# A change to a kernel

A Trainium2 kernel in raw Bass. Each change is traced through the code before it is run; then its result is given, and at the end why.

## The inputs

From the reference program:

~~~python
D_MODEL = 1024
BATCH = 1
SEQ = 256
DEPTH = 1
DEC_BATCH = 8
DEC_SEQ = 1
PAST_LEN = 1024
PAGE_SIZE = 128
H_A = 8
DH_A = 64
Q_BLOCK = 128
FORGET_BIAS = 7.0
H_B = 4
DK_B = 64
DV_B = 128
GLA_RANK = 16
GLA_TAU = 16.0
GLA_CHUNK = 64
N_EXPERTS = 32
TOP_K = 4
D_FF = 1024
SWIGLU_LIMIT = 7.0
SWIGLU_ALPHA = 1.702
MOE_BLOCK = 128
RMS_EPS = 1e-6
W_A = H_A * DH_A
WK_B = H_B * DK_B
WV_B = H_B * DV_B
IN_SIZES = (W_A, W_A, W_A, H_A, WK_B, WK_B, WV_B, WV_B, GLA_RANK, D_MODEL, D_MODEL)
D_IN = sum(IN_SIZES)
kernel_name = "fox_gla_parallel_moe_adaln_step"
_drawn_inputs = setup_inputs
def setup_inputs(seed: int = 0) -> dict:
    key = jax.random.key(seed)
    ks = jax.random.split(key, 40)
    n_pages = PAST_LEN // PAGE_SIZE
    n_phys = (DEC_BATCH * n_pages * 5) // 4
    f32 = jnp.float32
    def nrm(k, shape, scale):
        return jax.random.normal(k, shape, f32) * scale
    L = DEPTH
    d = D_MODEL
    inputs = {
        "x_prompt": nrm(ks[0], (BATCH, SEQ, d), 1.0),
        "x_sample": nrm(ks[1], (DEC_BATCH, DEC_SEQ, d), 1.0),
        "c_prompt": nrm(ks[2], (BATCH, d), 1.0),
        "c_sample": nrm(ks[3], (DEC_BATCH, d), 1.0),
        "cache_k": nrm(ks[4], (L, n_phys, PAGE_SIZE, H_A, DH_A), 1.0),
        "cache_v": nrm(ks[5], (L, n_phys, PAGE_SIZE, H_A, DH_A), 1.0),
        "cache_logf": jax.nn.log_sigmoid(FORGET_BIAS + nrm(ks[6], (L, n_phys, PAGE_SIZE, H_A), 1.0)),
        "state_gla": nrm(ks[7], (L, DEC_BATCH, H_B, DK_B, DV_B), 0.5),
        "page_table": jax.random.permutation(ks[8], n_phys)[:DEC_BATCH * n_pages]
                          .reshape(DEC_BATCH, n_pages).astype(jnp.int32),
        "g_mix": 1.0 + nrm(ks[9], (L, d), 0.01),
        "g_ffn": 1.0 + nrm(ks[10], (L, d), 0.01),
        "g_final": 1.0 + nrm(ks[11], (d,), 0.01),
        "w_ada": nrm(ks[12], (L, d, 6 * d), 0.5 * d ** -0.5),
        "b_ada": nrm(ks[13], (L, 6 * d), 0.01),
        "w_in": nrm(ks[14], (L, d, D_IN), d ** -0.5),
        "b_f": FORGET_BIAS + nrm(ks[15], (L, H_A), 0.5),
        "w_alpha": nrm(ks[16], (L, GLA_RANK, WK_B), GLA_RANK ** -0.5),
        "b_alpha": nrm(ks[17], (L, WK_B), 0.5),
        "g_gla": 1.0 + nrm(ks[18], (L, WV_B), 0.01),
        "w_branch": nrm(ks[19], (L, W_A + WV_B, d), W_A ** -0.5),
        "w_o": nrm(ks[20], (L, d, d), d ** -0.5),
        "w_router": nrm(ks[21], (L, d, N_EXPERTS), d ** -0.5),
        "b_router": nrm(ks[22], (L, N_EXPERTS), 0.01),
        "w_gu": nrm(ks[23], (L, N_EXPERTS, d, 2 * D_FF), d ** -0.5),
        "b_gu": nrm(ks[24], (L, N_EXPERTS, 2 * D_FF), 0.01),
        "w_d": nrm(ks[25], (L, N_EXPERTS, D_FF, d), D_FF ** -0.5),
        "b_d": nrm(ks[26], (L, N_EXPERTS, d), 0.01),
    }
    return inputs
def setup_inputs(seed=0):
    import zlib
    import numpy as np
    out = dict(_drawn_inputs(seed))
    spreads = {}
    factors = {'cache_k': 6.706,
     'cache_v': 5.467,
     'cache_logf': 200.0,
     'g_mix': 3.969,
     'g_ffn': 13.88,
     'g_final': 187.055,
     'g_gla': 30.05,
     'b_router': 24.821,
     'b_gu': 100.561,
     'b_d': 200.0}
    for name, (base, spread) in spreads.items():
        noise = np.random.default_rng([zlib.crc32(name.encode()), seed]).standard_normal(out[name].shape)
        drawn = base * np.exp(spread * noise) if base else spread * noise
        out[name] = __import__('jax').numpy.asarray(drawn.astype(out[name].dtype))
    for name, factor in factors.items():
        out[name] = (out[name] * factor).astype(out[name].dtype)
    return out
~~~

## The kernel

This version passes the check below. Parts that the changes do not touch are left out, as marked.

~~~python
from contextlib import ExitStack
import concourse.bass as bass
import numpy as np
from concourse import mybir
F32 = mybir.dt.float32
I32 = mybir.dt.int32
U32 = mybir.dt.uint32
ALU = mybir.AluOpType
ACT = mybir.ActivationFunctionType
AX_X = mybir.AxisListType.X
P = 128
D = 1024
KT = D // P
TP = 256
NS = 8
T = TP + NS
HA, DH = 8, 64
WA = HA * DH
HB, DK, DV = 4, 64, 128
# ... lines 20 to 51 left out
def decoder_step(nc, x_prompt, x_sample, c_prompt, c_sample, cache_k, cache_v, cache_logf, state_gla,
# ... lines 53 to 56 left out
    with ExitStack() as ctx:
        def sb(name, shape, dt=F32):
            return ctx.enter_context(nc.sbuf_tensor(name, shape, dt))
        def sem(name):
            return ctx.enter_context(nc.semaphore(name))
        ps = ctx.enter_context(nc.psum_tensor("ps", [P, 8, 512], F32))
        ring = sb("ring", [P, SLOTS, SLOT])
        ident = sb("ident", [P, P])
        ones = sb("ones", [P, P])
        before = sb("before", [P, P])
        after = sb("after", [P, P])
# ... lines 68 to 81 left out
        tok = sb("tok", [P, 3, D])
        zone = sb("zone", [P, 10560])
        k_tok = sb("k_tok", [P, 3, WA])
        v_tok = sb("v_tok", [P, 2, WA])
        oT = sb("oT", [P, 4, T])
        attn = sb("attn", [P, 4, 384])
        gla_S = sb("gla_S", [P, NCH, 2, DV])
# ... lines 89 to 92 left out
        def part(base, rows, off, *dims):
            n = int(np.prod(dims))
            ap = base[rows, off:off + n]
            if len(dims) == 2:
                return ap.rearrange("p (a b) -> p a b", b=dims[1])
            if len(dims) == 3:
# ... lines 99 to 104 stand in the diff
        qbT = part(zone, ALLP, 3168, 2, T)
        kbT = part(zone, ALLP, 3696, 2, T)
        vbT = part(zone, ALLP, 4224, 4, T)
# ... lines 108 to 113 left out
        vec_rows = part(zone, slice(0, N_VEC), 0, P)
        k_new_rows, v_new_rows = k_tok[0:NS, 2, :], k_tok[32:32 + NS, 2, :]
        fT = part(zone, slice(0, HA), 6336, T)
        f_nabs = part(zone, slice(0, HA), 7888, T)
        alrT = part(zone, slice(0, 16), 7888, T)
        al_x = part(zone, ALLP, 6336, 2, T)
        al_d = part(zone, ALLP, 6864, 2 * NCH, CH)
        al_b = part(zone, ALLP, 7376, 2 * NCH, CH)
        e_q = part(zone, ALLP, 7888, 2 * NCH, CH)
        e_k = part(zone, ALLP, 8400, 2 * NCH, CH)
# ... lines 124 to 129 stand in the diff
        c_rows = hT[0:9, :, :].rearrange("p a b -> p (a b)")[:, 0:D]
        junk = hT[:, :, :].rearrange("p a b -> p (a b)")[:, D + 64:2 * D + 64]
        rstd_diag = attn[:, 0, :].rearrange("p (t c) -> p t c", t=3)
# ... lines 133 to 138 left out
        vb_rows = attn_flat[0:NS, 1024:1536]
        o_rows = vb_rows
# ... lines 141 to 162 left out
        def tiny(rows, *dims):
# ... lines 164 to 166 left out
            return part(small, slice(0, rows), off, *dims)
# ... lines 168 to 195 left out
        row_t = attn_flat[:, 384:384 + T]
        landed = [sem(f"landed{s}") for s in range(SLOTS)]
        items_used = sem("items_used")
# ... lines 199 to 205 stand in the diff
            if name not in named:
                named[name] = sem("s_" + name)
            return named[name]
        v_index, a_index, q_index = {}, {}, {}
# ... lines 210 to 216 left out
        def slot_ap(item):
            return ring[:, landing[item][0], :]
        def arrived(eng, item):
            eng.wait_ge(landed[landing[item][0]], landing[item][1])
# ... lines 221 to 228 left out
        def load_pages(eng, item, half, done):
            b, slot = int(item[1:]), landing[item][0]
            rows = (cache_k if item[0] == "K" else cache_v)[0].rearrange("n s h d -> n s (h d)")
            order = range(half * PAGES // 2, (half + 1) * PAGES // 2)
            pages = [eng.value_load(pages_row[0:1, b * PAGES + j:b * PAGES + j + 1], min_val=0, max_val=N_PHYS - 1)
                     for j in order]
            for j, page in zip(order, pages):
                eng.dma_start(ring[:, slot, j * WA:(j + 1) * WA],
# ... lines 237 to 239 left out
        def _(pe):
            def vector_bank():
                n = len(v_index)
                if n >= 3:
                    pe.wait_ge(vector_free, n - 2)
                return ps[:, 2 + n % 3, :]
            def vector_filled(ins, name):
                ins.then_inc(vector_full, 1)
                v_index[name] = len(v_index) + 1
# ... lines 249 to 256 left out
            def from_vector(name):
                pe.wait_ge(vector_free, v_index[name])
# ... lines 259 to 269 left out
            pe.wait_ge(sig("ident"), 1)
# ... lines 271 to 284 left out
            def modulate(first, bank, n_parts):
                for n in n_parts:
# ... lines 287 to 299 left out
                    else:
                        vector_filled(ins, f"mod{first // 4}")
                        freed[item] = (vector_full, len(v_index))
            def turn_modulation(n):
                if n == 1:
                    pe.wait_ge(sig("mod1_rows"), 1)
                else:
                    from_vector(f"mod{n}")
                bank = vector_bank()
                for j in range(4):
                    ins = transpose(bank[:, j * P:(j + 1) * P], mod_rows[:, j * P:(j + 1) * P])
                vector_filled(ins, f"modT{n}")
            from_vector("cT")
            pe.wait_ge(sig("rstd_diag"), 1)
            bank = vector_bank()
# ... lines 315 to 317 left out
            vector_filled(ins, "rstd")
            modulate(0, vector_bank(), range(4))
            turn_modulation(0)
            def project(item, col, width, name, last=False, free=True):
                w = slot_ap(item)[:, 0:WIN[item][1] * KT].rearrange("p (k c) -> p k c", k=KT)
                c0 = col - WIN[item][0]
                to_vector = name == "fa"
                bank = vector_bank() if to_vector else scalar_bank()
# ... lines 326 to 329 left out
                                    start=(k == 0), stop=(k == KT - 1))
                if to_vector:
                    vector_filled(ins, name)
                else:
# ... lines 334 to 345 stand in the diff
            arrived(pe, "ka")
            project("ka", KA, P, "k0")
            bank = vector_bank()
            from_scalar("q3")
            for i in range(4):
                ins = transpose(bank[0:NS, i * P:(i + 1) * P], qT[:, i, TP:T])
# ... lines 352 to 360 stand in the diff
            arrived(pe, "fqk")
            project("fqk", FA, HA, "fa")
            for name, src in (("k", kT), ("v", vT)):
                from_scalar(f"{name}3")
                for t, (t0, tn) in enumerate(TOK_TILES):
                    bank = vector_bank()
                    for i in range(4):
                        ins = transpose(bank[0:tn, i * P:(i + 1) * P], src[:, i, t0:t0 + tn])
                    vector_filled(ins, f"{name}_tok{t}")
            project("fqk", QB, P, "qb0")
            pe.wait_ge(sig("neg_cum"), 1)
            bank = vector_bank()
# ... lines 373 to 376 left out
            vector_filled(ins, "f_tok")
            pe.wait_ge(sig("qk_new"), 1)
            bank = vector_bank()
# ... lines 380 to 382 left out
            vector_filled(ins, "new")
            def head_scores(h):
                i, half = h // 2, slice(64 * (h % 2), 64 * (h % 2) + 64)
                bank = vector_bank()
                for t in range(2):
                    c0, n = (0, P) if t == 0 else (P, 2 * P)
                    pe.matmul(bank[:, c0:c0 + n], qT[half, i, t * P:(t + 1) * P], kT[half, i, 0:n],
                              start=True, stop=False)
                    row = 64 * (h % 2) + h
                    ins = pe.matmul(bank[:, c0:c0 + n], ident[half, row:row + 1].to_broadcast([64, P]),
# ... lines 393 to 401 left out
            def head_values(h):
                from_scalar(f"turned{h}")
                if h % 2 == 0:
                    pv_bank[0] = vector_bank()
                half = slice(64 * (h % 2), 64 * (h % 2) + 64)
                out = pv_bank[0][half, :]
# ... lines 408 to 412 left out
                if h % 2 == 1:
                    vector_filled(ins, f"o{h // 2}")
                else:
                    ins.then_inc(sig("pv_even"), 1)
            from_vector("v_tok1")
# ... lines 418 to 420 left out
            for s in range(len(tiles)):
                item, col, width, name = tiles[s]
                if s == 0 or tiles[s - 1][0] != item:
                    arrived(pe, item)
                project(item, col, width, name, last=(s + 1 == len(tiles) or tiles[s + 1][0] != item))
                if s < HA:
                    head_scores(s)
                if 1 <= s <= HA:
                    head_turn(s - 1)
# ... lines 430 to 437 stand in the diff
                bank = vector_bank()
                vector_filled(pe.matmul(bank[:, 0:T], w_alpha_sb[:, i * P:(i + 1) * P], alrT[:, :],
                                        start=True, stop=True), f"alpha{i}")
            for c in range(NCH):
                bank = scalar_bank()
                for h in range(HB):
                    ins = transpose(bank[0:CH, h * DV:(h + 1) * DV], vbT[:, h, c * CH:(c + 1) * CH])
                scalar_filled(ins, f"vb_tok{c}")
            bank = vector_bank()
            for h in range(HB):
                ins = transpose(bank[0:NS, h * DV:(h + 1) * DV], vbT[:, h, TP:T])
            vector_filled(ins, "vb_rows")
            modulate(4, ps[:, 7, :], [0, 1])
            pe.wait_ge(sig("tri"), 5)
            pe.wait_ge(sig("qg_kg"), 2)
            for i in range(2):
                for f in range(2):
                    half = slice(64 * f, 64 * f + 64)
                    bank = vector_bank()
                    for c in range(NCH):
                        ins = pe.matmul(bank[0:CH, c * CH:(c + 1) * CH], e_k[half, i * NCH + c, :],
                                        e_q[half, i * NCH + c, :], start=True, stop=True)
                    vector_filled(ins, f"A{i}{f}")
            pe.wait_ge(sig("lf_rows"), 16)
            bank = vector_bank()
            for h in range(HA):
                ins = transpose(bank[:, h * 64:(h + 1) * 64], lf_rows[:, h:h + HA * (PAGE - 1) + 1:HA])
            vector_filled(ins, "past_lf")
            modulate(4, ps[:, 7, :], [2])
# ... lines 467 to 473 left out
            for i in range(2):
                for c2 in range(2):
                    bank = vector_bank()
# ... lines 477 to 479 left out
                    vector_filled(ins, f"kv{i}{c2}")
            modulate(4, ps[:, 7, :], [3])
            pe.wait_ge(sig("qe"), 1)
            from_vector("kv11")
            for h in range(HB):
                i, f = h // 2, h % 2
                bank = vector_bank()
                for c in range(NCH):
                    ins = pe.matmul(bank[:, c * CH:(c + 1) * CH], vb_tok[:, c, h * DV:(h + 1) * DV],
# ... lines 489 to 492 left out
                vector_filled(ins, f"ob{h}")
            from_vector("past_lf")
            pe.wait_ge(sig("tri"), 5)
            bank = vector_bank()
            vector_filled(pe.matmul(bank[:, :], ones[:, :], past_lf.rearrange("p a b -> p (a b)"),
                                    start=True, stop=True), "page_sums")
            bank = vector_bank()
            vector_filled(pe.matmul(bank[:, :], after[:, :], past_lf.rearrange("p a b -> p (a b)"),
                                    start=True, stop=True), "in_page_suffix")
            gate_tiles = [(item, m) for item in ("ga0", "ga1", "gb0", "gb1") for m in range(4)]
            def gate_tile():
                item, m = gate_tiles.pop(0)
                if m == 0:
                    arrived(pe, item)
                project(item, WIN[item][0] + m * P, P, f"{item}_{m}", last=(m == 3))
# ... lines 508 to 522 stand in the diff
            for b in range(NS):
                for i in range(2):
                    ins = pe.matmul(out[:, i, :, b], state[:, b, i, :], qb_new[:, i, b, :],
                                    start=True, stop=True)
            vector_filled(ins, "ob_new")
            freed["state"] = (vector_full, len(v_index))
            gate_tile()
            pe.wait_ge(sig("ob_sq"), 1)
            for h in range(HB):
                bank = vector_bank()
                vector_filled(pe.matmul(bank[:, 0:T], ones[:, :], ob_sq[:, h, :], start=True, stop=True),
                              f"ob_ss{h}")
            pe.wait_ge(sig("dec_max"), 1)
            bank = vector_bank()
            vector_filled(transpose(bank[0:64, 0:P], dec_max), "dec_maxT")
            gate_tile()
            pe.wait_ge(sig("dec_diag"), 1)
            bank = vector_bank()
            vector_filled(pe.matmul(bank[:, 0:64], ones[0:64, :], dec_diag, start=True, stop=True), "dec_top")
            gate_tile()
            pe.wait_ge(sig("dec_probs"), 1)
            bank = vector_bank()
            vector_filled(pe.matmul(bank[:, :], ones[:, :], dec_scores[:, :, :].rearrange("p a b -> p (a b)"),
                                    start=True, stop=True), "dec_sums")
            pe.wait_ge(sig("values_cleared"), 1)
            def cached_values(b):
                arrived(pe, f"V{b}")
# ... lines 550 to 552 left out
                v = slot_ap(f"V{b}")[:, 0:PAGES * WA].rearrange("p (j c) -> p j c", j=PAGES)
# ... lines 554 to 661 left out
            def expert_slot(kind, i, n, edge):
                _, slot, value = expert_load(kind, i, n, edge)
# ... lines 664 to 765 left out
            pe.wait_ge(vector_free, len(v_index))
# ... lines 767 to 782 left out
        def _(act):
# ... lines 784 to 797 left out
            def take(name):
                act.wait_ge(scalar_full, a_index[name])
                return ps[:, (a_index[name] - 1) % 2, :]
# ... lines 801 to 828 left out
            def tile_out(name):
# ... lines 830 to 834 left out
                elif name.startswith("kb"):
                    copy_out(kbT[:, i, :], name)
# ... lines 837 to 848 left out
            def head_turned(h):
                if h >= 2 and h % 2 == 0:
                    act.wait_ge(sig("pv_even"), h // 2)
                if h >= 2 and h % 2 == 1:
                    act.wait_ge(vector_full, v_index[f"o{h // 2 - 1}"])
                copy_out(attn[:, 2 + h % 2, :], f"turned{h}", cols=3 * P)
            tile_out("qb0")
            names = ["qb1", "kb0", "kb1"] + [f"vb{i}" for i in range(4)] + [f"rb{i}" for i in range(4)] + ["alr"]
            for s, name in enumerate(names):
                tile_out(name)
                if 1 <= s <= HA:
                    head_turned(s - 1)
                if s < HA:
                    head_exp(s)
            for c in range(NCH):
                copy_out(vb_tok[:, c, :], f"vb_tok{c}", rows=CH, cols=512)
            log1p_exp(al_nabs, "al_nabs", "al_log")
            act.wait_ge(sig("al_d"), 1)
            d = al_d.rearrange("p a b -> p (a b)")
            nc.scalar.activation(e_q.rearrange("p a b -> p (a b)"), d, ACT.Exp).then_inc(sig("al_exp"), 1)
            nc.scalar.activation(e_k.rearrange("p a b -> p (a b)"), d, ACT.Exp, scale=-1.0)\
                .then_inc(sig("al_exp"), 1)
            nc.scalar.activation(e_b.rearrange("p a b -> p (a b)"), al_b.rearrange("p a b -> p (a b)"),
                                 ACT.Exp).then_inc(sig("al_exp"), 1)
            act.wait_ge(sig("la_new"), 1)
# ... lines 874 to 879 stand in the diff
            def take_gates(n):
                for _ in range(n):
                    name = gate_names.pop(0)
# ... lines 883 to 885 left out
            act.wait_ge(vector_free, v_index[f"ob_ss{HB - 1}"])
# ... lines 887 to 892 left out
            def squares_and_root(x_ready, sq_ready, sums, rms_ready):
# ... lines 894 to 896 left out
                act.wait_ge(vector_free, v_index[sums])
                nc.scalar.activation(row_t, row_t, ACT.Sqrt).then_inc(sig(rms_ready), 1)
            squares_and_root("x1", "x1_sq", "x1_ss", "x1_rms")
            for t, (t0, tn) in enumerate(TOK_TILES[0:2]):
                for g in range(2):
                    copy_out(tok[0:tn, t, g * 512:(g + 1) * 512], f"h2_tok{t}{g}", rows=tn, cols=512)
            act.wait_ge(sig("top_shift"), 1)
            nc.scalar.activation(logits, logits, ACT.Exp).then_inc(sig("top_exp"), 1)
            def take_gathered(q):
                for i in range(KT // 2):
                    act.wait_ge(sig("filled"), q * 10 + (i + 1))
                    for kk in range(2):
                        ins = nc.scalar.activation(
                            xg[:, 2 * i + kk, :, 0:PCAP],
                            ps[:, 6 + i % 2, kk * 4 * PCAP:(kk + 1) * 4 * PCAP].rearrange("p (e s) -> p e s", s=PCAP),
# ... lines 912 to 921 left out
            def take_put(q):
                for par in range(2):
                    act.wait_ge(sig("filled"), q * 10 + (9 + par))
                    nc.scalar.activation(putT[:, par, :], ps[:, 6 + par, 0:T], ACT.Copy).then_inc(sig("read"), 1)
# ... lines 926 to 962 left out
        def _(dve):
            steps = [0]
            def chain(ins):
                steps[0] += 1
                ins.then_inc(vstep, 1)
                dve.wait_ge(vstep, steps[0])
            def take(name):
                dve.wait_ge(vector_full, v_index[name])
                return ps[:, 2 + (v_index[name] - 1) % 3, :]
            def give(ins, name, then_read=False):
                ins.then_inc(vector_free, 1)
                if then_read:
                    dve.wait_ge(vector_free, v_index[name])
# ... lines 976 to 992 left out
            V.tensor_scalar(rstd, ssq, 1.0 / D, EPS, ALU.mult, ALU.add).then_inc(sig("x_var"), 1)
            dve.wait_ge(sig("x_rms"), 1)
            chain(V.reciprocal(rstd, rstd))
            dve.wait_ge(sig("ident"), 1)
            V.tensor_reduce(head_of_row, ident[:, :].rearrange("p (q h) -> p h q", h=32)[:, 0:HA, :], AX_X, ALU.add)
            for t in range(3):
                ins = V.tensor_scalar(rstd_diag[:, t, :], ident[:, :], rstd[:, t:t + 1], None, ALU.mult)
            ins.then_inc(sig("rstd_diag"), 1)
            def modulation_rows(n):
                give(V.tensor_copy(mod_rows, take(f"mod{n}")), f"mod{n}")
            def modulation(n):
                bank = take(f"modT{n}")
                b = vec["b_ada"][:, 16 * n:16 * n + 16].rearrange("p (q j) -> p q j", j=4)
                give(V.tensor_tensor(modT[:, 16 * n:16 * n + 16, :].rearrange("p (q j) c -> p q j c", j=4),
                                     bank.rearrange("p (j q c) -> p q j c", j=4, q=4)[:, :, :, 0:9],
                                     b.unsqueeze(3).to_broadcast([P, 4, 4, 9]), ALU.add),
                     f"modT{n}", then_read=True)
            def normed(gain, shift, g, scale, done):
                V.scalar_tensor_tensor(out=gain[:, :, :], in0=modT[:, scale:scale + KT, :], scalar=1.0,
                                       in1=across(vec[g], 9), op0=ALU.add, op1=ALU.mult)
                chain(V.tensor_tensor(hT[:, :, TP:T], xT[:, :, TP:T],
                                      row_t[:, TP:T].unsqueeze(1).to_broadcast([P, KT, NS]), ALU.mult))
                chain(V.tensor_tensor(hT[:, :, TP:T], hT[:, :, TP:T], gain[:, :, 1:9], ALU.mult))
                V.tensor_tensor(hT[:, :, TP:T], hT[:, :, TP:T], modT[:, shift:shift + KT, 1:9], ALU.add)
                for k in range(KT + 1):
                    if k < KT:
                        V.scalar_tensor_tensor(out=hT[:, k, 0:TP], in0=xT[:, k, 0:TP], scalar=gain[:, k, 0:1],
                                               in1=row_t[:, 0:TP], op0=ALU.mult, op1=ALU.mult)\
                            .then_inc(sig(done + "_scaled"), 1)
                    if k:
                        dve.wait_ge(sig(done + "_scaled"), k)
                        V.tensor_scalar(hT[:, k - 1, 0:TP], hT[:, k - 1, 0:TP], modT[:, shift + k - 1, 0:1], None,
                                        ALU.add).then_inc(sig(done), 1)
            give(V.tensor_copy(row_t, take("rstd")[:, 0:T]), "rstd", then_read=True)
            modulation_rows(0)
            modulation(0)
            normed(gain1, 0, "g_mix", KT, "hT")
# ... lines 1030 to 1045 stand in the diff
                    .then_inc(keys_used, 1)
            give(V.tensor_copy(q_rows, take("q_rows")[0:NS, :]), "q_rows")
            dve.wait_ge(scalar_free, a_index["k3"])
            qk = qk_new.rearrange("p (i f) b -> p i f b", f=2)
            for f in range(2):
                half = slice(64 * f, 64 * f + 64)
                ins = V.tensor_tensor(qk[half, :, f, :], qT[half, :, TP:T], kT[half, :, TP:T], ALU.mult)
            ins.then_inc(sig("qk_new"), 1)
            for b in range(2):
                for part_no in range(2):
                    keys_half(b, part_no)
            dve.wait_ge(sig("small_loads"), 32)
            give(V.tensor_scalar(fT, take("fa")[0:HA, 0:T], b_f_col[:, 0:1], None, ALU.add), "fa",
# ... lines 1059 to 1062 left out
            for name, dst in (("k", k_tok), ("v", v_tok)):
                for t, (t0, tn) in enumerate(TOK_TILES):
                    out = dst[:, t, :] if t < 2 else k_new_rows if name == "k" else v_new_rows
                    give(V.tensor_copy(out, take(f"{name}_tok{t}")[0:tn, :]), f"{name}_tok{t}")
            dve.wait_ge(sig("f_log"), 1)
            chain(V.tensor_tensor(fT, fT, f_nabs, ALU.subtract))
            chain(V.tensor_tensor_scan(neg_cum[0:HA, 0:TP], ones[0:HA, 0:1].to_broadcast([HA, TP]), fT[:, 0:TP],
                                       0.0, ALU.mult, ALU.subtract))
            V.tensor_copy(neg_cum[64:64 + HA, 0:TP], neg_cum[0:HA, 0:TP])
            V.tensor_tensor(f_diag, across(ident[0:HA, 0:HA], NS),
                            fT[:, TP:T].unsqueeze(1).to_broadcast([HA, HA, NS]), ALU.mult)\
                .then_inc(sig("neg_cum"), 1)
            bank = take("f_tok")
# ... lines 1076 to 1120 left out
            give(V.tensor_copy(vb_rows, take("vb_rows")[0:NS, :]), "vb_rows")
            dve.wait_ge(sig("al_log"), 1)
            chain(V.tensor_tensor(al_x, al_x, al_nabs, ALU.subtract))
            V.tensor_scalar(la_new, al_x[:, :, TP:T], 1.0 / TAU, None, ALU.mult).then_inc(sig("la_new"), 1)
            chain(V.tensor_scalar(e_q.rearrange("p (i c) t -> p i (c t)", i=2), al_x[:, :, 0:TP], 1.0 / TAU, None,
                                  ALU.mult))
            for ic in range(2 * NCH):
                ins = V.tensor_tensor_scan(al_b[:, ic, :], ones[:, 0:CH], e_q[:, ic, :], 0.0, ALU.mult, ALU.add)
            chain(ins)
            chain(V.tensor_tensor(al_d, al_b, al_b[:, :, CH // 2 - 1:CH // 2].to_broadcast([P, 2 * NCH, CH]),
                                  ALU.subtract))
            V.tensor_scalar(al_d, al_d, EXP_CLAMP, -EXP_CLAMP, ALU.min, ALU.max).then_inc(sig("al_d"), 1)
            qb_p = qbT[:, :, 0:TP].rearrange("p i (c t) -> p i c t", t=CH)
            kb_p = kbT[:, :, 0:TP].rearrange("p i (c t) -> p i c t", t=CH)
# ... lines 1135 to 1139 left out
            V.tensor_tensor(al_d, al_b[:, :, CH - 1:CH].to_broadcast([P, 2 * NCH, CH]), al_b, ALU.subtract)\
# ... lines 1141 to 1143 left out
            for f in range(2):
                half = slice(64 * f, 64 * f + 64)
                ins = V.tensor_tensor(qe[half, f, :, :].rearrange("p (i c) t -> p i c t", i=2),
                                      by_tile(e_b[half, :, :]), qb_p[half, :, :, :], ALU.mult)
# ... lines 1148 to 1151 left out
            keep = keep_s_le_t[:, :].bitcast(U32).unsqueeze(1).to_broadcast([CH, NCH, CH])
            for i in range(2):
                for f in range(2):
                    bank = take(f"A{i}{f}")
# ... lines 1156 to 1161 stand in the diff
                for c2 in range(2):
                    bank = take(f"kv{i}{c2}")
                    for c in (2 * c2, 2 * c2 + 1):
                        for f in range(2):
                            half = slice(64 * f, 64 * f + 64)
                            kv = bank[half, (c % 2) * 256 + f * DV:(c % 2) * 256 + (f + 1) * DV]
                            if c == 0:
                                ins = V.tensor_copy(gla_S[half, 0, i, :], kv)
                            else:
                                ins = V.scalar_tensor_tensor(out=gla_S[half, c, i, :], in0=gla_S[half, c - 1, i, :],
                                                             scalar=e_b[half, i * NCH + c, CH - 1:CH], in1=kv,
                                                             op0=ALU.mult, op1=ALU.add)
                        if c % 2 == 0:
                            chain(ins)
                        elif (i, c2) == (1, 1):
# ... lines 1177 to 1183 stand in the diff
            dve.wait_ge(sig("stored_early"), 16 * 6)
            for h in range(HB):
                give(V.tensor_copy(obT[:, h, 0:TP], take(f"ob{h}")[:, 0:TP]), f"ob{h}")
            dve.wait_ge(sig("mod1_full"), 1)
            V.tensor_copy(mod_rows, ps[:, 7, :]).then_inc(sig("mod1_rows"), 1)
            give(V.tensor_copy(past_suffix, take("page_sums")[:, :].rearrange("p (a j) -> p a j", j=PAGES)),
                 "page_sums", then_read=True)
            for j in range(PAGES - 2, 0, -1):
                chain(V.tensor_tensor(past_suffix[:, :, j:j + 1], past_suffix[:, :, j:j + 1],
                                      past_suffix[:, :, j + 1:j + 2], ALU.add))
            dve.wait_ge(keys_used, 2 * NS)
            ds_ = dec_scores[:, :, :]
            give(V.tensor_tensor(ds_, ds_, take("in_page_suffix")[:, :].rearrange("p (a j) -> p a j", j=PAGES),
                                 ALU.add), "in_page_suffix", then_read=True)
            chain(V.tensor_tensor(ds_[:, :, 0:PAGES - 1], ds_[:, :, 0:PAGES - 1], past_suffix[:, :, 1:PAGES], ALU.add))
            chain(V.tensor_tensor(ds_, ds_, f_new.rearrange("p h b -> p (h b)").unsqueeze(2)
                                  .to_broadcast([P, HA * NS, PAGES]), ALU.add))
# ... lines 1201 to 1204 left out
            state = slot_ap("state")[:, 0:NS * 2 * DV].rearrange("p (b i v) -> p b i v", b=NS, i=2)
            arrived(dve, "state")
            dve.wait_ge(sig("a_new"), 1)
            chain(V.tensor_tensor(state, state, la_new.rearrange("p i b -> p b i").unsqueeze(3)
                                  .to_broadcast([P, NS, 2, DV]), ALU.mult))
# ... lines 1210 to 1224 stand in the diff
            V.tensor_tensor(ob_sq, obT, obT, ALU.mult).then_inc(sig("ob_sq"), 1)
            for h in range(HB):
                give(V.tensor_scalar(ob_rs[:, h, :], take(f"ob_ss{h}")[:, 0:T], 1.0 / DV, EPS, ALU.mult, ALU.add),
                     f"ob_ss{h}", then_read=(h == HB - 1))
            bank = take("dec_maxT")
            give(V.tensor_reduce(dec_m, bank[0:64, 0:P], AX_X, ALU.max), "dec_maxT", then_read=True)
            V.tensor_scalar(dec_diag, ident[0:64, 0:64], dec_m, None, ALU.mult).then_inc(sig("dec_diag"), 1)
            give(V.tensor_copy(dec_top, take("dec_top")[:, 0:64]), "dec_top", then_read=True)
            V.tensor_tensor(ds_, ds_, dec_top.unsqueeze(2).to_broadcast([P, HA * NS, PAGES]), ALU.subtract)
# ... lines 1234 to 1238 left out
            for h in range(HB):
# ... lines 1240 to 1242 left out
            bank = take("dec_sums")
            dve.wait_ge(sig("dec_probs"), 1)
            inv = dec_inv.rearrange("p h b -> p (h b)")
            give(V.tensor_reduce(inv, bank[:, :].rearrange("p (a j) -> p a j", j=PAGES), AX_X, ALU.add), "dec_sums",
                 then_read=True)
            chain(V.tensor_tensor(inv, inv, s_new.rearrange("p h b -> p (h b)"), ALU.add))
# ... lines 1249 to 1251 left out
            for f in range(2):
                half = slice(64 * f, 64 * f + 64)
                ins = V.tensor_tensor(o_new[half, :, :], vT[half, :, TP:T], p_new[half, :, f, :], ALU.mult)
# ... lines 1255 to 1261 left out
            V.tensor_copy(o_rows, ps[0:NS, 7, :]).then_inc(sig("o_rows"), 1)
# ... lines 1263 to 1265 left out
            for f in range(2):
                half = slice(64 * f, 64 * f + 64)
# ... lines 1268 to 1278 left out
            for m in range(KT):
# ... lines 1280 to 1284 left out
                V.tensor_tensor(xT[:, m, TP:T], xT[:, m, TP:T], tmp, ALU.add).then_inc(sig("x1"), 1)
# ... lines 1286 to 1387 left out
            def rounds_and_gates():
# ... lines 1389 to 1393 left out
                V.tensor_scalar(rounds_i[0:1, 0:1], rounds_f[0:1, 1:2], 1.0, None, ALU.add).then_inc(sig("rounds"), 1)
# ... lines 1395 to 1400 left out
            def output_bias():
                dve.wait_ge(sig("gates_turned"), 1)
                V.tensor_copy(gatesT, ps[0:NE, 4, 0:T]).then_inc(sig("gatesT"), 1)
                for m in range(KT):
                    dve.wait_ge(sig("summed"), m + 1)
                    V.tensor_copy(acc[:, m, :], ps[:, 6 + m % 2, 0:T]).then_inc(sig("added"), 1)
# ... lines 1407 to 1415 left out
            for m in range(KT):
                V.scalar_tensor_tensor(out=xT[:, m, 0:TP], in0=acc[:, m, 0:TP], scalar=modT[:, 40 + m, 0:1],
                                       in1=xT[:, m, 0:TP], op0=ALU.mult, op1=ALU.add).then_inc(sig("x2"), 1)
# ... lines 1419 to 1423 left out
        def _(sp):
# ... lines 1425 to 1427 left out
            def load(item):
# ... lines 1429 to 1434 left out
                s, _ = landing[item]
                dst = ring[:, s, :]
                if item[0:3] == "ada":
                    a = int(item[3:])
                    part_no, kp = a // 4, a % 4
# ... lines 1440 to 1467 left out
            for item in ITEMS:
# ... lines 1469 to 1475 left out
                if item == "K2":
                    sp.wait_ge(vector_free, v_index["f_tok"])
# ... lines 1478 to 1485 left out
            def load_expert(kind, n, pair, edge, phase_one=False):
                for i in range(8 if kind == "gu" else 4):
                    number, slot, _ = expert_load(kind, i, n, edge)
# ... lines 1489 to 1514 left out
            for g in range(2):
                cols = slice(g * 512, (g + 1) * 512)
                sp.wait_ge(scalar_free, a_index[f"y_tok1{g}"])
                sp.dma_start(y_prompt[0].rearrange("(t p) d -> p t d", p=P)[:, :, cols], tok[:, 0:2, cols])\
                    .then_inc(sig("stored"), 16)
                sp.wait_ge(scalar_free, a_index[f"y_tok2{g}"])
                sp.dma_start(y_sample.rearrange("b s d -> (b s) d")[:, cols], tok[0:NS, 2, cols])\
# ... lines 1522 to 1525 left out
        def _(pool):
            nc.gpsimd.memset(ident[:, :], 0.0).then_inc(gstep, 1)
# ... lines 1528 to 1531 left out
            nc.gpsimd.affine_select(out=ident[:, :], in_=ident[:, :], compare_op=ALU.not_equal, fill=1.0,
                                    base=0, pattern=[[-1, P]], channel_multiplier=1).then_inc(sig("ident"), 1)
# ... lines 1534 to 1543 left out
            nc.gpsimd.iota(slots_iota[:, :], pattern=[[1, PCAP]], base=0, channel_multiplier=0,
                           allow_small_or_imprecise_dtypes=True).then_inc(sig("tri"), 1)
            pool.wait_ge(sig("pages"), 32)
# ... lines 1547 to 1552 stand in the diff
                                    gla_S[:, NCH - 1, i, :]).then_inc(sig("gla_stored"), 16)
            def load_values(item):
                pool.wait_ge(*freed[ITEMS[ITEMS.index(item) - SLOTS]])
# ... lines 1556 to 1562 stand in the diff
            pool.wait_ge(sig("state_stored"), 16)
            for b in range(2, NS):
                load_values(f"V{b}")
            pool.wait_ge(sig("mixed"), 1)
# ... lines 1567 to 1571 left out
            nc.gpsimd.dma_start(b_r, b_router[0].partition_broadcast(P)).then_inc(sig("b_r"), 16)
# ... lines 1573 to 1577 left out
_OUTS = [(1, TP, D), (NS, 1, D), (1, 1, TP, HA, DH), (1, 1, TP, HA, DH), (1, 1, TP, HA), (1, 1, HB, DK, DV),
         (1, NS, 1, HA, DH), (1, NS, 1, HA, DH), (1, NS, 1, HA), (1, NS, HB, DK, DV)]
def kernel(**inputs):
# ... lines 1581 to 1584 left out
    for name in _INS:
        a = np.ascontiguousarray(inputs[name])
        arrays[f"in_{name}"] = a
        args.append(nc.dram_tensor(f"in_{name}", a.shape, mybir.dt.from_np(a.dtype), kind="ExternalInput").ap())
    for i, shape in enumerate(_OUTS):
        args.append(nc.dram_tensor(f"out_{i}", shape, F32, kind="ExternalOutput").ap())
# ... lines 1591 to 1593 left out
~~~

## The check

Each version is built for the chip and then run in the instruction-level simulator with its race detector on. The run must end, and the outputs must be finite and agree with the reference within bounds. A version can fail by a data race, a semaphore race, a deadlock, NaN or inf, wrong values, a read of memory that it has not written, or a refusal by the build. The simulator fills memory that was never written with NaN and refuses most reads of bytes that still belong to an earlier tile.

## Change 1, to the kernel above

~~~diff
--- before.py
+++ after.py
@@ -99,6 +99,8 @@
                 return ap.rearrange("p (a b c) -> p a b c", b=dims[1], c=dims[2])
             return ap
         ALLP = slice(0, P)
+        q_dram = nc.dram_tensor("q_dram", [NS, WA], F32).ap()
+        vb_dram = nc.dram_tensor("vb_dram", [NS, HB * DV], F32).ap()
         qT = part(zone, ALLP, 0, 4, T)
         kT = part(zone, ALLP, 1056, 4, T)
         vT = part(zone, ALLP, 2112, 4, T)
@@ -124,6 +126,7 @@
         e_b = part(zone, ALLP, 8912, 2 * NCH, CH)
         q_rows = part(zone, slice(0, NS), 9936, WA)
         qe = part(zone, ALLP, 9424, 2, 2 * NCH, CH)
+        q_all = tok[:, :, :].rearrange("p a (b c) -> p (a b) c", c=WA)
         masked = tok[:, 0, :].rearrange("p (n c) -> p n c", n=2)
         kd_tok = tok[0:CH, 0, :].rearrange("p (i c k) -> p i c k", i=2, c=NCH)
         vb_tok = tok[0:CH, 1:3, :].rearrange("p a (c v) -> p (a c) v", v=HB * DV)
@@ -199,7 +202,6 @@
         keys_used = sem("keys_used")
         vector_full, vector_free = sem("vector_full"), sem("vector_free")
         scalar_full, scalar_free = sem("scalar_full"), sem("scalar_free")
-        query_full, query_free = sem("query_full"), sem("query_free")
         vstep, astep, gstep = sem("vstep"), sem("astep"), sem("gstep")
         named = {}
         def sig(name):
@@ -334,12 +336,6 @@
                     scalar_filled(ins, name)
                 if last:
                     freed[item] = (scalar_full, len(a_index))
-            def query_rows(b):
-                if b >= 2:
-                    pe.wait_ge(query_free, b - 1)
-                ins = pe.matmul(ps[:, 5 + b % 2, :], ident[0:NS, b:b + 1].to_broadcast([NS, P]), q_rows,
-                                start=True, stop=True)
-                ins.then_inc(query_full, 1)
             arrived(pe, "qa")
             for i in range(4):
                 project("qa", QA + i * P, P, f"q{i}", last=(i == 3))
@@ -352,9 +348,6 @@
             vector_filled(ins, "q_rows")
             for i in range(1, 4):
                 project("ka", KA + i * P, P, f"k{i}", last=(i == 3))
-            from_vector("q_rows")
-            query_rows(0)
-            query_rows(1)
             arrived(pe, "va")
             for i in range(4):
                 project("va", VA + i * P, P, f"v{i}", last=(i == 3))
@@ -430,8 +423,6 @@
                 if s % 2 == 1 and 3 <= s < HA + 3:
                     head_values(s - 3)
                     head_values(s - 2)
-                if s % 2 == 0 and 2 + s // 2 < NS:
-                    query_rows(2 + s // 2)
             from_scalar("alr")
             pe.wait_ge(sig("small_loads"), 32)
             for i in range(2):
@@ -508,15 +499,9 @@
             gate_tile()
             turn_modulation(1)
             gate_tile()
-            from_vector("vb_rows")
-            for b in range(NS):
-                if b in (3, 6):
-                    gate_tile()
-                bank = vector_bank()
-                vector_filled(pe.matmul(bank[:, :], ident[0:NS, b:b + 1].to_broadcast([NS, P]), vb_rows,
-                                        start=True, stop=True), f"v_row{b}")
-            gate_tile()
-            from_vector("v_row7")
+            for _ in range(3):
+                gate_tile()
+            pe.wait_ge(sig("state_new"), 1)
             state = slot_ap("state")[:, 0:NS * 2 * DV].rearrange("p (b i v) -> p b i v", b=NS, i=2)
             bank = vector_bank()
             out = bank[:, 0:64].rearrange("p (i f b) -> p i f b", i=2, f=2, b=16)[:, :, :, 0:NS]
@@ -874,6 +859,7 @@
             nc.scalar.activation(la_new, la_new, ACT.Exp).then_inc(sig("a_new"), 1)
             act.wait_ge(sig("al_rest"), 1)
             nc.scalar.activation(d, d, ACT.Exp).then_inc(sig("rest_exp"), 1)
+            act.wait_ge(keys_used, 2 * NS)
             for i in range(2):
                 copy_out(kd_tok[:, i, :, :].rearrange("p c k -> p (c k)"), f"kd_tok{i}", rows=CH, cols=512)
             gate_names = [f"{item}_{m}" for item in ("ga0", "ga1", "gb0", "gb1") for m in range(4)]
@@ -1030,16 +1016,11 @@
             def keys_half(b, part_no):
                 if part_no == 0:
                     arrived(dve, f"K{b}")
-                    dve.wait_ge(query_full, b + 1)
+                    dve.wait_ge(sig(f"q_all{b // 2}"), 16)
                 n = PAGES // 2
                 kc = slot_ap(f"K{b}")[:, part_no * n * WA:(part_no + 1) * n * WA]\
                     .rearrange("p (j c) -> p j c", c=WA)
-                ins = V.tensor_tensor(kc, kc, ps[:, 5 + b % 2, :].unsqueeze(1).to_broadcast([P, n, WA]), ALU.mult)
-                if part_no == 1:
-                    ins.then_inc(query_free, 1)
-                    dve.wait_ge(query_free, b + 1)
-                else:
-                    chain(ins)
+                chain(V.tensor_tensor(kc, kc, q_all[:, b % 6, :].unsqueeze(1).to_broadcast([P, n, WA]), ALU.mult))
                 V.tensor_reduce(dec_scores[:, b:HA * NS:NS, part_no * n:(part_no + 1) * n]
                                 .rearrange("p h j -> p j h"),
                                 kc.rearrange("p j (h d) -> p j h d", d=DH), AX_X, ALU.add)\
@@ -1156,6 +1137,7 @@
                     give(V.copy_predicated(A_T[:, i, f, :].rearrange("p (c t) -> p c t", t=CH), keep,
                                            bank[0:CH, 0:TP].rearrange("p (c t) -> p c t", t=CH)), f"A{i}{f}")
             keys_half(NS - 1, 0)
+            keys_half(NS - 1, 1)
             give(V.tensor_copy(past_lf, take("past_lf")[:, :].rearrange("p (a j) -> p a j", j=PAGES)), "past_lf",
                  then_read=True)
             for i in range(2):
@@ -1177,7 +1159,6 @@
                             give(ins, f"kv{i}{c2}")
                         else:
                             give(ins, f"kv{i}{c2}", then_read=True)
-            keys_half(NS - 1, 1)
             for b in range(2):
                 ins = V.memset(ps[:, 5 + b, :], 0.0)
             ins.then_inc(sig("values_cleared"), 1)
@@ -1210,15 +1191,11 @@
             for f in range(2):
                 half = slice(64 * f, 64 * f + 64)
                 ins = V.tensor_copy(qb_new[half, :, :, f], qbT[half, :, TP:T])
-            for b in range(NS):
-                bank = take(f"v_row{b}")
-                for i in range(2):
-                    for f in range(2):
-                        half, h = slice(64 * f, 64 * f + 64), 2 * i + f
-                        ins = V.scalar_tensor_tensor(out=state[half, b, i, :], in0=bank[half, h * DV:(h + 1) * DV],
-                                                     scalar=kbT[half, i, TP + b:TP + b + 1],
-                                                     in1=state[half, b, i, :], op0=ALU.mult, op1=ALU.add)
-                give(ins, f"v_row{b}")
+            dve.wait_ge(sig("v_all"), 32)
+            v_all = slot_ap("state")[:, NS * 2 * DV:2 * NS * 2 * DV].rearrange("p (b i v) -> p b i v", b=NS, i=2)
+            chain(V.tensor_tensor(v_all, v_all, kbT[:, :, TP:T].rearrange("p i b -> p b i").unsqueeze(3)
+                                  .to_broadcast([P, NS, 2, DV]), ALU.mult))
+            V.tensor_tensor(state, state, v_all, ALU.add).then_inc(sig("state_new"), 1)
             bank = take("ob_new")
             give(V.tensor_copy(obT[:, :, TP:T], bank[:, 0:64].rearrange("p (h b) -> p h b", h=4)[:, :, 0:NS]),
                  "ob_new", then_read=True)
@@ -1547,6 +1524,24 @@
             nc.gpsimd.indirect_dma_start(
                 out=lf_rows, out_offset=None, in_=cache_logf[0].rearrange("n s h -> n (s h)"),
                 in_offset=bass.IndirectOffsetOnAxis(ap=pages_col[:, 0:1].bitcast(U32), axis=0)).then_inc(sig("lf_rows"), 16)
+            pool.wait_ge(vector_free, v_index["q_rows"])
+            nc.gpsimd.dma_start(q_dram, q_rows).then_inc(sig("q_stored"), 16)
+            pool.wait_ge(sig("q_stored"), 16)
+            for n in range(4):
+                if n == 3:
+                    pool.wait_ge(keys_used, 4)
+                nc.gpsimd.dma_start(q_all[:, 2 * (n % 3):2 * (n % 3) + 2, :],
+                                    q_dram[2 * n:2 * n + 2, :].partition_broadcast(P)).then_inc(sig(f"q_all{n}"), 16)
+            pool.wait_ge(vector_free, v_index["vb_rows"])
+            nc.gpsimd.dma_start(vb_dram, vb_rows).then_inc(sig("v_stored"), 16)
+            pool.wait_ge(sig("v_stored"), 16)
+            arrived(pool, "state")
+            for f in range(2):
+                nc.gpsimd.dma_start(
+                    slot_ap("state")[64 * f:64 * f + 64, NS * 2 * DV:2 * NS * 2 * DV]
+                    .rearrange("p (b i v) -> p b i v", b=NS, i=2),
+                    vb_dram.rearrange("b (i f v) -> f b i v", i=2, f=2)[f].partition_broadcast(64))\
+                    .then_inc(sig("v_all"), 16)
             pool.wait_ge(vector_free, v_index["kv11"])
             for i in range(2):
                 nc.gpsimd.dma_start(gla_prompt[0, 0, 2 * i:2 * i + 2].rearrange("f k v -> (f k) v"),
@@ -1556,7 +1551,7 @@
                 load_pages(pool, item, 1, sig(f"second_half_{item}"))
             for b in (0, 1):
                 load_values(f"V{b}")
-            pool.wait_ge(vector_free, v_index[f"v_row{NS - 1}"])
+            pool.wait_ge(sig("state_new"), 1)
             nc.gpsimd.dma_start(gla_sample[0].rearrange("b (i f) k v -> (f k) (b i) v", f=2),
                                 slot_ap("state")[:, 0:NS * 2 * DV].rearrange("p (a v) -> p a v", v=DV))\
                 .then_inc(sig("state_stored"), 16)
~~~

### Trace

**Step 1, hunks.**
1. New DRAM tensors `q_dram` [8,512] and `vb_dram` [8,512].
2. New view `q_all` over all of `tok`, six slots of 512 floats.
3. Semaphores `query_full` and `query_free` go.
4. PE `query_rows` (banks 5 and 6) and its three call sites go, together with `from_vector("q_rows")`.
5. PE: the eight `v_row{b}` matmuls go. Three gate tiles remain, then a wait on `state_new`.
6. ACT: `act.wait_ge(keys_used, 2 * NS)` before the `kd_tok` copies.
7. DVE `keys_half`: waits `q_all{b // 2}` and multiplies by `q_all[:, b % 6, :]`.
8. DVE: `keys_half(7, 1)` moves ahead of `past_lf`.
9. DVE: the `v_row` loop becomes a multiply of `v_all` and one add, raising `state_new`.
10. Pool: q and vb rows go to DRAM and return broadcast; `gla_sample` waits `state_new`.

**Step 2, shapes.** `tok` is [P,3,1024], so `q_all` is [P,6,512]. For n=0 the slots are 0:2 from rows 0:2; n=1 gives 2:4; n=2 gives 4:6; n=3 gives 0:2 from rows 6:8. Reads: b=0 slot 0, b=5 slot 5, b=6 slot 0, b=7 slot 1. The indices agree. Each `q_all{n}` gets one increment of 16 and is waited at 16, so a completed DMA is what DVE sees.

**Step 3, DRAM round trip.** The DMA page of the Trainium skill says two DMAs on one queue are not ordered and the reader must wait on the writer's completion. `pool.wait_ge(sig("q_stored"), 16)` and `pool.wait_ge(sig("v_stored"), 16)` do that. The source `q_rows` sits at zone 9936 to 10448, and `qe` spans 9424 to 10448. Could DVE write `qe` during the store? DVE has waited `q_all0` first, issued after `q_stored`, so this overlap is ordered.

**Step 4, the v part.** `vb_dram.rearrange("b (i f v) -> f b i v")[f]` gives h = 2i+f, broadcast to 64 partitions. The destination is [64,8,2,128] in columns 2048 to 4096. `cached_values` views a slot as PAGES*WA = 8*512 = 4096 columns, so it fits. `arrived(pool, "state")` places the write after the previous occupant. The product with `kbT[:, :, TP:T]` as b, i matches the removed scalar `kbT[half, i, TP + b]`. The multiply is chained before the add. PE and Pool wait `state_new`. `vb_rows` is reused as `o_rows` only after `v_all` reached 32, hence after `v_stored`. This part is sound.

**Step 5, deadlock.** Pool waits `keys_used` 4 before n=3; those four halves need only `q_all0` and K0, K1. ACT waits for 16 before `kd_tok`; the last two halves on DVE stand before `take("past_lf")` and the `kv` banks, which need `kd_tok`. Left at its old place after the `kv` loop, `keys_half(7, 1)` would have closed a cycle; the move avoids it. K7's slot history is left out, but the old code also needed K7 before DVE reached the `kv` banks. No cycle shows.

**Step 6, who else owns `tok`.** Three aliases stand beside `q_all`:
- `kd_tok = tok[0:CH, 0, :]`, slots 0 and 1;
- `vb_tok = tok[0:CH, 1:3, :]`, four rows of 512, exactly slots 2 to 5 on partitions 0 to 63;
- `masked = tok[:, 0, :]` with n=2, slots 0 and 1 on all partitions.

`kd_tok` is closed by the new wait for 16.

**Step 7, `vb_tok`.** ACT runs `copy_out(vb_tok[:, c, :], ...)` for c=0..3, landing on the queries of b=2, 3, 4, 5. Is it ordered after their reads? No `keys_used` wait stands before it; the added wait comes later in ACT's stream. The removed block matters here: at s=10 `query_rows(7)` waited `query_free` for 6, so PE had seen the multiplies of b=0..5 before the vb transposes. That wait is gone. What remains is indirect: with fills ending scores7, o2, o3, alpha0, alpha1, the bank for alpha1 waits until o2 is freed, and `turned7` follows head 7's DVE work. Whether the halves of b=5 precede those points depends on lines 1076 to 1120, which are left out. This stays possible, not proved.

**Step 8, `masked`.** Two halves of 512 columns fit the attention scores: `head_scores` fills 128 + 256 = 384 columns and heads alternate by parity, as `attn[:, 2 + h % 2, :]` does. The writing and reading lines are left out; by its shape and name it holds masked scores between DVE and ACT during the head loop. The head loop follows `keys_half` of b=0 and 1, since `f_tok`, which the scores need, is taken after them.

Does Pool's refill respect it? For n=3 the only gate is `pool.wait_ge(keys_used, 4)`, met when K1's second half is reduced. The DMA then writes `tok[:, 0, :]` on 128 partitions while DVE goes on through `fa`, the k and v rows, and the heads. Nothing printed on DVE waits `q_all3` until `keys_half(6, 0)`. So the refill and the first writes to `masked` have no order. Even a refill that landed early would be overwritten by head scores before b=6 and b=7 read it.

**Step 9, the rest.** `values_cleared` memsets banks 5 and 6, which lost their only printed earlier user. `tok`'s initial x rows are consumed before `rstd`, which precedes `q_rows`. Tensor operands on DVE are SBUF on the same start quadrant, and the q store, unlike PSUM, is a legal DMA source.

**Step 10, weighing.** The DRAM round trips, the state update and the wait graph hold up. The weak place is the reuse of `tok`: the n=3 refill against `masked`, on nearly any schedule if `masked` serves the head loop, and `vb_tok` against the queries of b=5 as a second candidate. Wrong values would follow, but the race detector meets the unordered accesses first. The forecast is a data race; the doubt lies in the unseen uses of `masked`.

Verdict before the run: it fails with a data race (chance of passing: 30 in 100).

### Result

The version failed with a data race.

~~~text
RaceCondition: Single-core race (core 0)
WRITE(tok) without proper synchronization with prior op READ(tok) which is DVE instruction #158, but this WRITE is only synchronized with DVE instructions through #157.
Prior Instruction I-4860 : DVE TensorTensor out=[dt.float32@ring_set+14720:[[25344, 128], [1, 2048]]] in=[dt.float32@ring_set+14720:[[25344, 128], [1, 2048]], dt.float32@tok_set+2560:[[3072, 128], [0, 4], [1, 512]]] op=AluOpType.mult  update:S[vstep]++1
Current Instruction I-4047 : ACT Activation wait:S[scalar_full]>=37 out=[dt.float32@tok_set+2560:[[3072, 64], [1, 512]]] in=[dt.float32@ps_set:[[4096, 64], [1, 512]], 0, 1, 0] func=ActivationFunctionType.Copy  update:S[scalar_free]++1
~~~

## Trying a fix

Step 7 found this. Offset 2560 is slot 5 of `q_all`, read for b=5, and row c=3 of `vb_tok`; `scalar_full>=37` fits that copy. ACT reaches only DVE #157. The repair must order ACT's copies after all twelve halves of b=0 to 5.

~~~diff
--- before.py
+++ after.py
@@ -846,4 +846,5 @@
                 if s < HA:
                     head_exp(s)
+            act.wait_ge(keys_used, 12)
             for c in range(NCH):
                 copy_out(vb_tok[:, c, :], f"vb_tok{c}", rows=CH, cols=512)
~~~

Each half raises `keys_used` once, after its chained multiply, so 12 covers slots 2 to 5. The old `query_rows(7)` needed b=5 finished before the `alr` projection, so DVE's order should close no cycle with ACT here. Slots 0 and 1 already have the wait for 16. `masked` against the n=3 refill stays unseen, but its two rows of 512 and `head_of_row` suggest late use on banks 5 and 6. A hidden later fault remains the doubt. Chance of passing: 85 in 100.

The patched version passed the check.

The run confirms that twelve halves suffice and that the wait closes no cycle in the simulator; the patched version was not run on a chip. The patch cures the fault. It orders somewhat more than the bytes ask: the copy for c=0, which lands on the slot of b=2, waits for the halves of b=5 as well. The ascending order of the halves and the late use of `masked` were read into left-out lines, and the pass does not show which lines use `masked`.

## Why change 1 failed

The rule that decides the case is the message's, and the overview page of the Trainium skill agrees: engines synchronize only through semaphores. Before the change the queries sat in PSUM banks 5 and 6, so `vb_tok` overlapped no query. A chip would be exposed too, since ACT could replace queries under DVE's read (not run).

The trace in hindsight. The outcome was right, but the lead cause was the wrong one. Step 7 held the real pair and saw that a removed wait had ordered PE behind those reads. It left this as "possible, not proved", resting on left-out DVE lines, and step 10 ranked it "a second candidate".

Step 8 is not borne out. "So the refill and the first writes to `masked` have no order" was inferred with the users of `masked` and much of DVE's head loop left out. The patched version keeps that refill and its `keys_used` 4 gate, and the race detector accepts it. The claim that head scores would overwrite an early refill falls too, since the patched version also passes the check of values. Step 10's "on nearly any schedule" falls with it. The result also settles the doubt in step 7: the inherited order stops one DVE instruction short.

To carry over. When a broadcast moves from PSUM into an SBUF buffer with aliases, list each alias by offset and see that each write through it is ordered after the earlier readers of the bytes that it covers, by a wait of its own or by a chain of waits. Check too which orders the removed semaphore waits had supplied.
